# SBUF layout of the HGRN, FFN and attention pools, home of attention's small tiles, and the route of the relative-bias table into DRAM

A Trainium2 kernel in Tile, reviewed for correctness before it was run.

## The reference

~~~python
import math
import jax, jax.numpy as jnp
from jax import lax
import numpy as np
D_MODEL = 1024
BATCH = 1
SEQ = 512
DEPTH = 2
N_A = DEPTH // 2
N_B = DEPTH - N_A
HG_HEADS = 8
HG_EXPAND = 128
HG_FDIM = HG_HEADS * HG_EXPAND
HG_HEAD_V = D_MODEL // HG_HEADS
HG_CHUNK = 64
DA_HEADS = 8
DA_HEAD_DIM = D_MODEL // (2 * DA_HEADS)
DA_V_DIM = 2 * DA_HEAD_DIM
DA_QDIM = DA_HEADS * 2 * DA_HEAD_DIM
DA_VDIM_TOTAL = DA_HEADS * DA_V_DIM
Q_BLOCK = 128
REL_BUCKETS = 32
REL_MAX_DIST = 128
D_FF = 2816
CONV_W = 3
EPS = 1e-6
kernel_name = 'yoco_hgrn2_diffattn_convffn'
def rmsnorm(x, g):
    x32 = x.astype(jnp.float32)
    y = x32 * lax.rsqrt(jnp.mean(x32 * x32, axis=-1, keepdims=True) + EPS)
    return (y * g.astype(jnp.float32)).astype(x.dtype)
def hgrn2_mixer(h, w_in, w_out, g_norm, lb):
    B, T, _ = h.shape
    proj = h @ w_in
    q, f, i, g = jnp.split(proj, [HG_FDIM, 2 * HG_FDIM, 3 * HG_FDIM], axis=-1)
    q = jax.nn.silu(q)
    log_f = jnp.logaddexp(jnp.log(lb), jnp.log1p(-lb) + jax.nn.log_sigmoid(f.astype(jnp.float32)))
    k = -jnp.expm1(log_f)
    nc = T // HG_CHUNK
    def chunks(a, hd):
        return a.reshape(B, nc, HG_CHUNK, HG_HEADS, hd).swapaxes(0, 1)
    xs = (chunks(q, HG_EXPAND), chunks(k, HG_EXPAND), chunks(i, HG_HEAD_V), chunks(log_f, HG_EXPAND))
    causal = jnp.tril(jnp.ones((HG_CHUNK, HG_CHUNK), dtype=bool))[None, :, :, None, None]
    def step(S, blk):
        qb, kb, vb, lfb = blk
        b = jnp.cumsum(lfb, axis=1)
        b_last = b[:, -1]
        o_inter = jnp.einsum('bthk,bhkv->bthv', qb * jnp.exp(b), S)
        rel = jnp.where(causal, b[:, :, None] - b[:, None, :], -jnp.inf)
        decay = jnp.exp(rel)
        scores = jnp.einsum('bthk,bshk,btshk->bhts', qb, kb, decay)
        o_intra = jnp.einsum('bhts,bshv->bthv', scores, vb)
        k_dec = kb * jnp.exp(b_last[:, None] - b)
        S_new = jnp.exp(b_last)[..., None] * S + jnp.einsum('bshk,bshv->bhkv', k_dec, vb)
        return S_new, o_inter + o_intra
    S0 = jnp.zeros((B, HG_HEADS, HG_EXPAND, HG_HEAD_V), jnp.float32)
    _, o = lax.scan(step, S0, xs)
    o = o.swapaxes(0, 1).reshape(B, T, HG_HEADS * HG_HEAD_V)
    o = rmsnorm(o, g_norm) * jax.nn.silu(g.astype(jnp.float32))
    return (o @ w_out).astype(h.dtype)
def t5_bucket(rel):
    max_exact = REL_BUCKETS // 2
    n = jnp.maximum(rel, 0)
    log_ratio = jnp.log(jnp.maximum(n, 1).astype(jnp.float32) / max_exact) / math.log(REL_MAX_DIST / max_exact)
    large = jnp.minimum(max_exact + (log_ratio * (REL_BUCKETS - max_exact)).astype(jnp.int32), REL_BUCKETS - 1)
    return jnp.where(n < max_exact, n, large)
def shared_kv(x, kv_norm, kv_w):
    B, T, _ = x.shape
    kv = rmsnorm(x, kv_norm) @ kv_w
    k = kv[..., :DA_QDIM].reshape(B, T, DA_HEADS, 2, DA_HEAD_DIM)
    v = kv[..., DA_QDIM:].reshape(B, T, DA_HEADS, DA_V_DIM)
    return k, v
def diff_attention(h, k, v, w_q, w_o, lam_q1, lam_k1, lam_q2, lam_k2, subln_g, rel_table, lambda_init):
    B, T, _ = h.shape
    q = (h @ w_q).reshape(B, T, DA_HEADS, 2, DA_HEAD_DIM) * (DA_HEAD_DIM ** -0.5)
    f32 = jnp.float32
    lam = (jnp.exp(jnp.sum(lam_q1.astype(f32) * lam_k1.astype(f32)))
           - jnp.exp(jnp.sum(lam_q2.astype(f32) * lam_k2.astype(f32))) + lambda_init)
    nb = T // Q_BLOCK
    q_blocks = q.reshape(B, nb, Q_BLOCK, DA_HEADS, 2, DA_HEAD_DIM).swapaxes(0, 1)
    k_pos = jnp.arange(T, dtype=jnp.int32)
    table = rel_table.astype(f32)
    def block(args):
        qb, bi = args
        q_pos = bi * Q_BLOCK + jnp.arange(Q_BLOCK, dtype=jnp.int32)
        rel = q_pos[:, None] - k_pos[None, :]
        bias = jnp.where((rel >= 0)[..., None], table[t5_bucket(rel)], -jnp.inf)
        bias = jnp.transpose(bias, (2, 0, 1))[None, :, None]
        s = jnp.einsum('bqhcd,bkhcd->bhcqk', qb, k, preferred_element_type=f32) + bias
        p = jax.nn.softmax(s, axis=-1)
        attn = p[:, :, 0] - lam * p[:, :, 1]
        return jnp.einsum('bhqk,bkhv->bqhv', attn, v, preferred_element_type=f32)
    o = lax.map(block, (q_blocks, jnp.arange(nb, dtype=jnp.int32)))
    o = o.swapaxes(0, 1).reshape(B, T, DA_HEADS, DA_V_DIM)
    o = rmsnorm(o, subln_g) * (1.0 - lambda_init)
    return (o.reshape(B, T, DA_VDIM_TOTAL) @ w_o).astype(h.dtype)
def conv_ffn(h, w_up, conv_w, conv_b, w_down):
    u = h @ w_up
    c = u.shape[-1]
    u = lax.conv_general_dilated(
        u, conv_w.reshape(CONV_W, 1, c).astype(u.dtype), window_strides=(1,),
        padding=[(CONV_W - 1, 0)], dimension_numbers=('NWC', 'WIO', 'NWC'),
        feature_group_count=c) + conv_b
    gate, val = jnp.split(u, 2, axis=-1)
    return ((jax.nn.silu(gate) * val) @ w_down).astype(h.dtype)
def setup_inputs(seed: int = 0) -> dict:
    key = jax.random.key(seed)
    ks = jax.random.split(key, 22)
    def nrm(k, shape, scale):
        return jax.random.normal(k, shape, jnp.float32) * scale
    def gain(k, shape):
        return 1.0 + nrm(k, shape, 0.02)
    D = D_MODEL
    return {
        'x': nrm(ks[0], (BATCH, SEQ, D), 1.0),
        'a_w_in': nrm(ks[1], (N_A, D, 3 * HG_FDIM + HG_HEADS * HG_HEAD_V), D ** -0.5),
        'a_w_out': nrm(ks[2], (N_A, HG_HEADS * HG_HEAD_V, D), (HG_HEADS * HG_HEAD_V) ** -0.5),
        'a_gnorm': gain(ks[3], (N_A, HG_HEADS * HG_HEAD_V)),
        'a_lb_logits': nrm(ks[4], (N_A + 1, HG_FDIM), 0.5),
        'b_w_q': nrm(ks[5], (N_B, D, DA_QDIM), D ** -0.5),
        'b_w_o': nrm(ks[6], (N_B, DA_VDIM_TOTAL, D), DA_VDIM_TOTAL ** -0.5),
        'b_lam_q1': nrm(ks[7], (N_B, DA_HEAD_DIM), 0.1),
        'b_lam_k1': nrm(ks[8], (N_B, DA_HEAD_DIM), 0.1),
        'b_lam_q2': nrm(ks[9], (N_B, DA_HEAD_DIM), 0.1),
        'b_lam_k2': nrm(ks[10], (N_B, DA_HEAD_DIM), 0.1),
        'b_subln': gain(ks[11], (N_B, DA_V_DIM)),
        'kv_norm': gain(ks[12], (D,)),
        'kv_w': nrm(ks[13], (D, DA_QDIM + DA_VDIM_TOTAL), D ** -0.5),
        'rel_table': nrm(ks[14], (REL_BUCKETS, DA_HEADS), 0.5),
        'norm_mix': gain(ks[15], (DEPTH, D)),
        'norm_ffn': gain(ks[16], (DEPTH, D)),
        'ffn_w_up': nrm(ks[17], (DEPTH, D, 2 * D_FF), D ** -0.5),
        'ffn_conv_w': nrm(ks[18], (DEPTH, CONV_W, 2 * D_FF), CONV_W ** -0.5),
        'ffn_conv_b': nrm(ks[19], (DEPTH, 2 * D_FF), 0.02),
        'ffn_w_down': nrm(ks[20], (DEPTH, D_FF, D), D_FF ** -0.5),
        'final_norm': gain(ks[21], (D,)),
    }
def reference(x, a_w_in, a_w_out, a_gnorm, a_lb_logits, b_w_q, b_w_o, b_lam_q1, b_lam_k1,
              b_lam_q2, b_lam_k2, b_subln, kv_norm, kv_w, rel_table, norm_mix, norm_ffn,
              ffn_w_up, ffn_conv_w, ffn_conv_b, ffn_w_down, final_norm):
    lbs = jnp.cumsum(jax.nn.softmax(a_lb_logits.astype(jnp.float32), axis=0), axis=0)
    k_shared = None
    v_shared = None
    for li in range(DEPTH):
        if li == N_A:
            k_shared, v_shared = shared_kv(x, kv_norm, kv_w)
        h = rmsnorm(x, norm_mix[li])
        if li < N_A:
            x = x + hgrn2_mixer(h, a_w_in[li], a_w_out[li], a_gnorm[li], lbs[li])
        else:
            j = li - N_A
            lambda_init = 0.8 - 0.6 * math.exp(-0.3 * li)
            x = x + diff_attention(h, k_shared, v_shared, b_w_q[j], b_w_o[j], b_lam_q1[j], b_lam_k1[j],
                                   b_lam_q2[j], b_lam_k2[j], b_subln[j], rel_table, lambda_init)
        x = x + conv_ffn(rmsnorm(x, norm_ffn[li]), ffn_w_up[li], ffn_conv_w[li], ffn_conv_b[li], ffn_w_down[li])
    return rmsnorm(x, final_norm)
_drawn_inputs = setup_inputs
def setup_inputs(seed=0):
    import zlib
    import numpy as np
    out = dict(_drawn_inputs(seed))
    spreads = {}
    factors = {'a_gnorm': 4.178,
     'b_lam_k1': 24.272,
     'b_lam_q2': 21.912,
     'b_lam_k2': 33.955,
     'b_subln': 24.53,
     'kv_norm': 4.083,
     'norm_ffn': 2.907,
     'final_norm': 7.537,
     'b_lam_q1': 8.0,
     'ffn_conv_b': 2.777}
    for name, (base, spread) in spreads.items():
        noise = np.random.default_rng([zlib.crc32(name.encode()), seed]).standard_normal(out[name].shape)
        drawn = base * np.exp(spread * noise) if base else spread * noise
        out[name] = __import__('jax').numpy.asarray(drawn.astype(out[name].dtype))
    for name, factor in factors.items():
        out[name] = (out[name] * factor).astype(out[name].dtype)
    return out
~~~

## The kernel before

This version passed the check below.

Parts that the change does not touch are left out, as marked.

~~~python
import math
from collections import deque
from contextlib import ExitStack
import numpy as np
import concourse.bass as bass
import concourse.tile as tile
from concourse import mybir
from concourse._compat import with_exitstack
F32 = mybir.dt.float32
F32R = mybir.dt.float32r
I32 = mybir.dt.int32
AF = mybir.ActivationFunctionType
ALU = mybir.AluOpType
AX = mybir.AxisListType
PSUM = bass.MemoryType.PSUM
P = 128
T = 512
D = 1024
KD = D // P
NH = 8
DFF = 2816
KF = DFF // P
EPS = 1e-6
KB, QB = 6, 3
ORDERED = {mybir.EngineType.PE, mybir.EngineType.DVE, mybir.EngineType.Activation, mybir.EngineType.Pool}
U0, U1, U2, U3 = 8, 2, 3, 1
PIECES = {0: 1, 1: 3, 3: 6, 6: 8}
WARM = 8
class Trunk:
    def __init__(self, tc, a, o):
        self.tc, self.nc, self.a, self.o = tc, tc.nc, a, o
    def enter(self, ctx):
        tc = self.tc
        self.cp = ctx.enter_context(tc.tile_pool(name="const", bufs=1))
        self.wp = ctx.enter_context(tc.tile_pool(name="weights", bufs=3))
        self.xp = ctx.enter_context(tc.tile_pool(name="xsplit", bufs=2 * KD))
        self.sp = ctx.enter_context(tc.tile_pool(name="small", bufs=2))
        self.dp = ctx.enter_context(tc.tile_pool(name="scratch", bufs=1, space=bass.MemoryType.DRAM))
    def const(self, shape, name, src=None, dt=F32):
        t = self.cp.tile(shape, dt, tag=name, name=name)
        if src is not None:
            self.nc.sync.dma_start(t, src)
        return t
    def split(self, x, hi, lo, gain=None):
# ... lines 45 to 52 left out
    def x_split(self, n, g, pool=None):
        pool = pool or self.xp
        g = None if g is None else self.gain(g, n)
        hi = pool.tile([P, T], F32R, tag="xs", name=f"xh{n}", bufs=2 * KD)
        lo = pool.tile([P, T], F32R, tag="xs", name=f"xl{n}", bufs=2 * KD)
        self.split(self.x[n], hi, lo, g)
        return hi, lo
    def stage(self, src, width=1024, gain=None, k0=0, cols=P):
        st = self.wp.tile([P, 1024], F32, tag="wst", name="wst", bufs=3)
        dst = st[:, :width]
        if len(src.shape) == 3:
            dst = dst.rearrange("p (n k) -> p n k", n=src.shape[1])
        self.nc.sync.dma_start(dst, src)
        if gain is not None:
            n = width // cols
            w = st[:, :width].rearrange("p (k c) -> p k c", k=n)
            g = self.gains[:, gain, k0:k0 + n].unsqueeze(2).broadcast_to([P, n, cols])
            self.nc.gpsimd.tensor_tensor(w, w, g, ALU.mult)
        return st
    def weight_tiles(self):
        return (self.wp.tile([P, 1024], F32R, tag="whi", name="whi"),
                self.wp.tile([P, 1024], F32R, tag="wlo", name="wlo"))
    def weight_split(self, st, width=1024):
        hi, lo = self.weight_tiles()
        self.split(st[:, :width], hi[:, :width], lo[:, :width])
        return hi, lo
    def weights(self, src, width=1024):
# ... lines 80 to 85 left out
    def banks(self, ctx, name, **tags):
        self.ps = ctx.enter_context(self.tc.tile_pool(name=f"ps_{name}", bufs=1, space=PSUM, reuse_waits="tile"))
        self.tags = tags
    def bank(self, tag="mm"):
        n, size = self.tags[tag]
        return self.ps.tile([P, size * T], F32, tag=tag, name=tag, bufs=n)
# ... lines 92 to 104 left out
    def norm_steps(self, acc, name, tag):
        got = []
        return (lambda: got.append(self.sums(acc, tag)),
                lambda: got.append(self.rstd(got[0], name, tag))), got
    def sq_add(self, acc, x, first, now=True):
# ... lines 110 to 113 left out
        sq = self.sp.tile([P, T], F32, tag="sq", name="sq", bufs=2)
# ... lines 115 to 117 left out
    def rsqrt_steps(self, out, ms, n):
        v, sp = self.nc.vector, self.sp
        def tmp(dt=F32):
            return sp.tile([P, 4], dt, tag="rs", name="rs", bufs=18)[:, :n]
# ... lines 122 to 134 left out
    def rsqrt(self, out, ms, n):
        for step in self.rsqrt_steps(out, ms, n):
            step()
    def sums(self, acc, tag, chunks=range(4)):
        ss = self.bank(tag)
        for c in chunks:
            self.nc.tensor.matmul(ss[:, c:c + 1], acc[:, c * P:(c + 1) * P], self.ones[:, 0:1], start=True, stop=True)
        return ss
    def by_column(self, out, col):
        self.nc.tensor.transpose(out, col.broadcast_to([P, P]), self.ident)
    def rstd(self, ss, name, tag, n=D):
        nc, sp = self.nc, self.sp
        ms = sp.tile([P, 4], F32, tag="rms", name=f"rms_{name}")
        nc.vector.tensor_scalar(ms, ss[:, 0:4], 1.0 / n, EPS, ALU.mult, ALU.add)
        rc = sp.tile([P, 4], F32, tag="rcol", name=f"rcol_{name}")
# ... lines 150 to 153 left out
        rb = sp.tile([P, T], F32, tag="rbc", name=f"rbc_{name}")
        nc.scalar.copy(rb, rb_ps)
        return rb, rc
    def setup(self):
        nc, a = self.nc, self.a
        nc.scalar.preload_act_table_set("sigmoid_and_others")
        self.gains = self.cp.tile([P, 7, KD], F32, tag="gains", name="gains")
        nc.sync.dma_start(self.gains, a["gains"])
        self.x = [self.const([P, T], f"x{n}") for n in range(KD)]
        self.ones = self.const([P, P], "ones")
        nc.gpsimd.memset(self.ones, 1.0)
    def setup_rest(self):
        nc, a = self.nc, self.a
        pk = self.cp.tile([P, 497], F32, tag="pack", name="pack")
# ... lines 168 to 173 left out
        self.mask = self.cp.tile([P, 144], I32, tag="mask", name="mask")
# ... lines 175 to 177 left out
    def begin(self, xs, acc, f_ps, q_ps):
        tc, nc, a = self.tc, self.nc, self.a
        v, s, pool = nc.vector, nc.scalar, nc.gpsimd
        raw = [self.wp.tile([P, 1024], F32, tag="wst", name="wst", bufs=3) for _ in range(2)]
        parts = [self.weight_tiles() for _ in range(2)]
        for k in range(KD):
            nc.sync.dma_start(self.x[k], a["x_t"][k])
            if k in PIECES:
                c = slice(k * P, PIECES[k] * P)
                for i in range(2):
                    nc.sync.dma_start(raw[i][:, c], a["w_fqg"][i][:, c])
        half = KD // 2
        sqs = [self.sp.tile([P, T], F32, tag="sq", name="sq", bufs=2) for _ in range(2)]
        acc2 = self.sp.tile([P, T], F32, tag="res", name="acc2", bufs=1)
# ... lines 192 to 195 left out
        with tc.manual_schedule(engines=ORDERED):
# ... lines 197 to 199 left out
            for k in range(KD):
# ... lines 201 to 211 left out
                elif k < half:
                    sq = self.sp.tile([P, T], F32, tag="rbc", name="sqp")
                    pool.tensor_tensor(sq, self.x[k], self.x[k], ALU.mult)
                    pool.tensor_tensor(acc, acc, sq, ALU.add)
            squares(KD - 1)
            v.tensor_tensor(acc, acc, acc2, ALU.add)
            self.summed = v.tensor_tensor(acc, acc, sqs[(KD - 1) % 2], ALU.add).ins
        with tc.issue_after(self.last[0]), tc.issue_after(self.last[1]):
            self.setup_rest()
    def hgrn(self, xs, acc, on_tile):
        tc, nc, a, sp = self.tc, self.nc, self.a, self.sp
        v, s = nc.vector, nc.scalar
        with ExitStack() as ctx:
            hp = ctx.enter_context(tc.tile_pool(name="hgrn", bufs=1))
            self.banks(ctx, "hgrn", mm=(4, 1), at=(4, 1))
            f_ps, q_ps = self.bank(), self.bank()
            self.begin(xs, acc, f_ps, q_ps)
            rb, rc = self.rstd(self.sums(acc, "at"), "n0", "at")
            dl = hp.tile([P, NH], F32, tag="dl", name="dl")
            v.tensor_tensor(dl, self.lbl[:, 0], self.lbl[:, 1], ALU.subtract)
            lb = hp.tile([P, NH], F32, tag="lb", name="lb")
            om = hp.tile([P, NH], F32, tag="om", name="om")
            s.activation(lb, dl, AF.Sigmoid)
            s.activation(om, dl, AF.Sigmoid, scale=-1.0)
            scd = [hp.tile([P, 4, P], F32, tag=f"scd{i}", name=f"scd{i}") for i in range(2)]
            sd = [hp.tile([P, 4, 32], F32, tag=f"sd{i}", name=f"sd{i}") for i in range(2)]
            for t in scd + sd:
                nc.gpsimd.memset(t, 0.0)
            oacc = hp.tile([P, T], F32, tag="oacc", name="oacc")
            ys = [(hp.tile([P, T], F32R, tag=f"yh{h}", name=f"yh{h}"),
                   hp.tile([P, T], F32R, tag=f"yl{h}", name=f"yl{h}")) for h in range(NH)]
            def big(tag, name, bufs):
                return hp.tile([P, T], F32, tag=tag, name=name, bufs=bufs)
            def project(n):
                w = self.weights(a["w_fqg"][n])
                ps = self.bank("mm")
                self.proj(ps, w, xs, range(KD))
                return ps
            def values(qt):
                ws = [self.weights(a["w_i"][qt, 0])]
                with tc.issue_after(self.summed):
                    ws.append(self.weights(a["w_i"][qt, 1]))
                vt = hp.tile([P, 4, 256], F32, tag="vt", name="vt", bufs=2)
# ... lines 255 to 264 left out
            def prep(h, f_ps, q_ps):
# ... lines 266 to 271 left out
                F = big("F", "F", 1)
# ... lines 273 to 279 left out
                r1 = hp.tile([P, 10, P], F32, tag="r1", name="r1", bufs=2)
                by4 = lambda t: t.rearrange("p (n i) -> p i n", i=4)
                v.tensor_tensor(r1[:, 0:4], by4(qe), by4(sq), ALU.mult)
                F4 = by4(F)
                v.tensor_tensor(r1[:, 4:6], r1[:, 1:3], F4[:, 1:3], ALU.mult)
                v.tensor_tensor(r1[:, 7], r1[:, 3], F4[:, 3], ALU.mult)
                v.tensor_tensor(r1[:, 6], r1[:, 5], F4[:, 1], ALU.mult)
                v.tensor_tensor(r1[:, 9], r1[:, 7], F4[:, 2], ALU.mult)
                v.tensor_tensor(r1[:, 8], r1[:, 9], F4[:, 1], ALU.mult)
                suf = hp.tile([P, 2, P], F32, tag="suf", name="suf")
                tot = hp.tile([P, P], F32, tag="tot", name="tot")
# ... lines 291 to 299 left out
                r2 = hp.tile([P, 7, 32, 4], F32, tag="r2", name="r2", bufs=1)
                n16 = lambda t: t.rearrange("p (n i) -> p i n", i=4)
                v.tensor_tensor(r2[:, 0:4, :, 0], n16(r1[:, 0]), n16(F4[:, 0]), ALU.mult)
                for o_, ty in ((1, 4), (2, 6), (3, 8)):
                    v.tensor_tensor(r2[:, 0:4, :, o_], n16(r1[:, ty]), n16(F4[:, 0]), ALU.mult)
                t4 = n16(tot)
                bc4 = lambda t: t.unsqueeze(len(t.shape)).broadcast_to(list(t.shape) + [4])
                v.tensor_tensor(r2[:, 4:6], r2[:, 2:4], bc4(t4[:, 1:3]), ALU.mult)
                v.tensor_tensor(r2[:, 6], r2[:, 5], bc4(t4[:, 1]), ALU.mult)
                su2 = hp.tile([P, 2, 32], F32, tag="su2", name="su2")
                tot16 = hp.tile([P, 32], F32, tag="tot16", name="tot16")
# ... lines 311 to 325 left out
                while b < 128:
                    n = T // (2 * b)
                    tv = tt.rearrange("p (n h) -> p h n", h=2)
                    half = lambda t: t.rearrange("p (n h o) -> p h n o", h=2, o=b)
                    bcb = lambda t: t.unsqueeze(2).broadcast_to([P, n, b])
                    qn, kn = big("Q", f"q{2 * b}", QB), big("K", f"k{2 * b}", KB)
                    s.copy(half(qn)[:, 0], half(qs[b])[:, 0])
# ... lines 333 to 335 left out
                    tn = hp.tile([P, n], F32, tag=f"tot{2 * b}", name=f"tot{2 * b}")
                    v.tensor_tensor(tn, tv[:, 0], tv[:, 1], ALU.mult)
                    b, tt = 2 * b, tn
                    qs[b], ks[b] = qn, kn
                return r1, r2, qs, ks, tt
            def intra(h, vt, r1, r2, qs, ks, tt):
                mm = nc.tensor.matmul
                pa = self.bank("at")
                for bk in range(16):
                    c, g = bk // 4, bk % 4
                    st = slice(32 * bk, 32 * bk + 32)
                    row = slice(32 * g, 32 * g + 32)
                    mm(pa[row, c * P:c * P + 80], ks[1][:, st], r1[:, :, 8 * bk:8 * bk + 8],
                       start=True, stop=True, tile_position=(0, 32 * g))
                    mm(pa[row, c * P + 80:c * P + 128], ks[4][:, st], r2[:, 1:7, 2 * bk:2 * bk + 2, :],
                       start=True, stop=True, tile_position=(0, 32 * g))
                pb = self.bank("at")
# ... lines 353 to 369 left out
                kt = hp.tile([P, 3 * P], F32, tag="kt", name="kt")
# ... lines 371 to 374 left out
                S = hp.tile([P, 3, P], F32, tag="S", name="S")
# ... lines 376 to 387 left out
                def put(dst, m, src):
                    m = m.unsqueeze(1).broadcast_to([P, 4] + list(m.shape)[1:])
                    v.copy_predicated(dst, m, src)
                put(sdv[:, :, 0:4], m1[:, 0:4], p1[:, :, 0:4])
# ... lines 392 to 394 left out
                for n in range(2):
                    put(sd16[:, :, 1:4, n], m2[:, 0:3, n], p2[:, :, 0:3, n])
                    put(sd16[:, :, 2:4, n], m2[:, 3:5, n], p2[:, :, 3:5, n])
                    put(sd16[:, :, 3, n], m2[:, 5, n], p2[:, :, 5, n])
                m16 = mk[:, 128:144].unsqueeze(1).broadcast_to([P, 4, 16])
                v.copy_predicated(sdt[:, :, 16:32], m16, pb[:, 0:64].rearrange("p (c o) -> p c o", c=4))
                for g in range(4):
# ... lines 402 to 426 left out
            def readout(h, o, gg):
                y = big("tmp", "y", 4)
                v.scalar_tensor_tensor(y, o, self.gain(6, h), gg, ALU.mult, ALU.mult)
                self.split(y, *ys[h])
            vt, pr, o = {}, {}, {}
            for h in range(NH):
                if h:
                    f_ps, q_ps = project(3 * h), project(3 * h + 1)
                pr[h] = prep(h, f_ps, q_ps)
                if h % 2 == 0:
                    vt[h // 2] = values(h // 2)
                if h:
                    o[h - 1] = keep(h - 1, intra(h - 1, vt[(h - 1) // 2], *pr.pop(h - 1)))
                if h > 1:
                    readout(h - 2, o[h - 2], gate(h - 2, project(3 * h - 4)))
                if h == 2:
                    self.bias_vector()
            gg = [gate(h, project(3 * h + 2)) for h in (NH - 2, NH - 1)]
            readout(NH - 2, o[NH - 2], gg[0])
            o[NH - 1] = keep(NH - 1, intra(NH - 1, vt[3], *pr.pop(NH - 1)))
            readout(NH - 1, o[NH - 1], gg[1])
            steps, got = self.norm_steps(oacc, "o", "at")
            self.residual(a["w_ao"], ys, KD, on_tile, lambda: got[1][0], True, between=steps,
                          extra=[self.bank("at") for _ in range(2)])
    def residual(self, w_src, ys, kt, on_tile, rb=None, late=False, extra=(), between=(), final=None):
        v = self.nc.vector
        def finish(n, ps):
            if rb is not None:
                t = self.sp.tile([P, T], F32, tag="res", name="res", bufs=1)
# ... lines 456 to 461 left out
        if late:
            n0 = 3
            banks = (list(extra) + [self.bank() for _ in range(n0)])[:n0]
            items = [(banks[n], self.weights(w_src[n])) for n in range(n0)]
            self.proj_first(items, ys, kt - 1, between)
            for n in range(n0):
                finish(n, items[n][0])
        for n in range(n0, KD):
            if final is not None and n == KD - 1:
                self.last_tile(w_src[n], ys, kt, *final)
                break
            ps = self.bank()
            for k0 in range(0, kt, 8):
                wd = min(8, kt - k0)
                w = self.weights(w_src[n, :, k0 * P:(k0 + wd) * P], wd * P) + (k0,)
                self.proj(ps, w, ys, range(k0, k0 + wd), 0, kt - 1)
            finish(n, ps)
    def last_tile(self, w_src, ys, kt, acc, out):
        nc, v, sp = self.nc, self.nc.vector, self.sp
        ws = []
        for k0 in range(0, kt, 8):
# ... lines 483 to 487 left out
        sq = [sp.tile([P, T], F32, tag="sq", name="sq", bufs=2) for _ in range(2)]
        def product(half, ks):
            for k in ks:
                hi, lo = ws[k // 8]
                c = slice(k % 8 * P, k % 8 * P + P)
                self.mm3(ps[half][:, :256], (hi[:, c], lo[:, c]), (ys[k][0][:, t[half]], ys[k][1][:, t[half]]),
                         k == 0, k == kt - 1)
        def scaled(n, c):
# ... lines 496 to 501 left out
        def tmp(dt=F32):
            return sp.tile([P, 4], dt, tag="rs", name="rs", bufs=18)[:, :2]
        def sums(src, half):
            return self.sums(src, "mm", (2 * half, 2 * half + 1))[:, 2 * half:2 * half + 2]
        def factor(half):
            ss = sums(sq[half], half)
            ms, mh, i = tmp(), tmp(), tmp(I32)
            v.scalar_tensor_tensor(ms, ss, 1.0 / D, before[half], ALU.mult, ALU.add)
# ... lines 510 to 528 left out
        def finish(half, rb):
            by_pool = (KD - 2, KD - 1) if half else (KD - 3, KD - 2, KD - 1)
            rs = sp.tile([P, T], F32, tag="rbc", name="rbc_fin")
            nc.scalar.copy(rs[:, :256], rb[1][:, :256])
            y = [self.xp.tile([P, 2, 256], F32, tag="xs", name="fin", bufs=2 * KD) for _ in range(KD // 2)]
            for n in by_pool:
                nc.gpsimd.tensor_tensor(y[n // 2][:, n % 2], xg[n][:, t[half]], rs[:, :256], ALU.mult)
            for n in range(by_pool[0]):
                v.tensor_tensor(y[n // 2][:, n % 2], xg[n][:, t[half]], rb[0][:, :256], ALU.mult)
            queues = (nc.sync, nc.scalar if half else nc.sync)
            for n in range(0, KD, 2):
                queues[n // 2 % 2].dma_start(out[n:n + 2, :, t[half]].rearrange("n p t -> p n t"), y[n // 2])
        with self.tc.manual_schedule(engines=ORDERED):
            xg = [self.xp.tile([P, T], F32, tag="xs", name="xg", bufs=2 * KD) for _ in range(KD)]
# ... lines 543 to 548 left out
            for half in range(2):
                v.tensor_scalar(before[half], sums(acc, half), 1.0 / D, EPS, ALU.mult, ALU.add)
            r = factor(0)
            product(1, range(4, kt - 6))
            rb = spread(r)
            finish(0, rb)
            product(1, range(kt - 6, kt))
            squares(1)
            finish(1, spread(factor(1)))
    def ffn(self, layer, xs, acc, on_tile, final=None):
        tc, nc, a = self.tc, self.nc, self.a
        v, s = nc.vector, nc.scalar
        with ExitStack() as ctx:
            fp = ctx.enter_context(tc.tile_pool(name=f"ffn{layer}", bufs=1, reuse_waits="tile"))
            self.banks(ctx, f"ffn{layer}", mm=(8, 1))
            us = [fp.tile([P, T + 2], F32, tag=f"u{i}", name=f"u{i}") for i in range(3)]
            for u in us:
                nc.gpsimd.memset(u[:, 0:2], 0.0)
            hid = [(fp.tile([P, T], F32R, tag=f"hh{j}", name=f"hh{j}"),
                    fp.tile([P, T], F32R, tag=f"hl{j}", name=f"hl{j}")) for j in range(KF)]
            count = 0
            def conv(ps, n):
                nonlocal count
                u = us[count % 3]
                count += 1
                w = lambda i: self.cw[:, layer, i, n:n + 1]
                v.tensor_tensor(u[:, 2:], ps, rb, ALU.mult)
                c = fp.tile([P, T], F32, tag="c", name="c", bufs=3)
                s.activation(c, u[:, 2:], AF.Identity, bias=self.cb[:, layer, n:n + 1], scale=w(2))
                v.scalar_tensor_tensor(c, u[:, 1:T + 1], w(1), c, ALU.mult, ALU.add)
                v.scalar_tensor_tensor(c, u[:, 0:T], w(0), c, ALU.mult, ALU.add)
                return c
            def pair(j, pg, pv):
                cg = conv(pg, j)
                s.activation(cg, cg, AF.Silu)
                cv = conv(pv, KF + j)
                v.tensor_tensor(cv, cv, cg, ALU.mult)
                self.split(cv, *hid[j])
            up = a["w_up"][layer]
            first = [(self.bank("mm"), self.weights(up[n])) for n in range(3)]
# ... lines 589 to 594 left out
            pair(1, first[2][0], ps3)
            for j in range(2, KF):
                pp = []
                for n in (2 * j, 2 * j + 1):
                    ps = self.bank("mm")
                    self.proj(ps, self.weights(up[n]), xs, range(KD))
                    pp.append(ps)
                pair(j, *pp)
            self.residual(a["w_down"][layer], hid, KF, on_tile, final=final)
    def bias_vector(self):
        nc, a = self.nc, self.a
        tab = self.sp.tile([P, T], F32, tag="sq", name="btab", bufs=2)
        nc.scalar.dma_start(tab[0:32, 0:NH + 384], a["rel"])
        u = self.sp.tile([P, T], F32, tag="sq", name="bvec", bufs=2)
        nc.scalar.dma_start(u[0:NH, 0:384], a["c_far"])
        ps = self.bank("at")
        nc.tensor.matmul(ps[:NH, :384], tab[0:32, 0:NH], tab[0:32, NH:NH + 384], start=True, stop=True)
        nc.vector.tensor_tensor(u[0:NH, 0:384], u[0:NH, 0:384], ps[:NH, :384], ALU.subtract)
        self.bdram = self.dp.tile([NH, P, 383], F32, tag="bdram", name="bdram")
        nc.sync.dma_start(self.bdram, u[0:NH, 0:383].unsqueeze(1).broadcast_to([NH, P, 383]))
    def attention(self, xkv, acc, on_tile):
        tc, nc, a = self.tc, self.nc, self.a
        v, s = nc.vector, nc.scalar
        mm = nc.tensor.matmul
        with ExitStack() as ctx:
            ap = ctx.enter_context(tc.tile_pool(name="attn", bufs=2, reuse_waits="tile"))
            self.banks(ctx, "attn", mm=(2, 1), sc=(4, 1), tp=(1, 1), po=(1, 1))
            def minus_lambda():
                lm = ap.tile([64, 4], F32, tag="lm", name="lm", bufs=1)
                nc.sync.dma_start(lm, a["lam"])
                pr = ap.tile([64, 2], F32, tag="lmp", name="lmp", bufs=1)
                v.tensor_tensor(pr, lm[:, 0:4:2], lm[:, 1:4:2], ALU.mult)
                pl = self.bank("mm")
                mm(pl[:, 0:2], self.ones[0:64, :], pr, start=True, stop=True)
                e = ap.tile([P, 2], F32, tag="lme", name="lme", bufs=1)
                s.activation(e, pl[:, 0:2], AF.Exp)
                d = ap.tile([P, 1], F32, tag="lmd", name="lmd", bufs=1)
                v.tensor_tensor(d, e[:, 1:2], e[:, 0:1], ALU.subtract)
                lam = ap.tile([P, 1], F32, tag="lam", name="lam", bufs=1)
                v.tensor_scalar(lam, d, -LAMBDA_INIT, None, ALU.add)
                return lam
            nbs = {}
            def bias(h0):
                nb = nbs[h0 // 2] = ap.tile([P, 2, T], F32, tag="nb", name="nb")
                nc.gpsimd.memset(nb[:, :, 0:256], 0.0)
                rows = self.bdram[h0:h0 + 2]
                nc.sync.dma_start(nb[:, :, 256:T], bass.AP(rows.tensor, rows.offset + P - 1,
                                                           [[382, P], [P * 383, 2], [1, 256]]))
            class Load:
                def __init__(me, src, gain=None, k0=0, cols=P):
                    me.src, me.gain, me.k0, me.cols = src, gain, k0, cols
                def stage(me):
                    me.st = self.stage(me.src, 1024, me.gain, me.k0, me.cols)
                def high(me):
                    me.w = self.weight_tiles()
                    s.copy(me.w[0], me.st)
                def low(me):
                    v.tensor_tensor(me.w[1], me.st, me.w[0].bitcast(F32), ALU.subtract)
            half = KD // 2
            def out_load(m, k0):
                return Load(a["w_o"][2 * m:2 * m + 2, :, k0 * P:(k0 + half) * P].rearrange("n p k -> p n k"))
            K = [[Load(a["w_kq"][2 * h], 2)] for h in range(NH)]
            Q = [[Load(a["w_kq"][2 * h + 1], 3)] for h in range(NH)]
            V = [[Load(a["w_v"][p, hf], 2, 4 * hf, 256) for hf in range(2)] for p in range(NH // 2)]
            O = [[out_load(m, k0) for m in range(KD // 2)] for k0 in (0, half)]
            order = [*K[0], *Q[0], *K[1], *V[0], *Q[1]]
            for p in range(1, NH // 2):
                order += [*K[2 * p], *Q[2 * p], *K[2 * p + 1], *Q[2 * p + 1], *V[p]]
            order += O[0] + O[1]
# ... lines 664 to 688 left out
            ys = [(ap.tile([P, T], F32R, tag=f"yh{h}", name=f"yh{h}", bufs=1),
                   ap.tile([P, T], F32R, tag=f"yl{h}", name=f"yl{h}", bufs=1)) for h in range(NH)]
            lam = minus_lambda()
            bias(0)
            side, chain = deque(), deque()
# ... lines 694 to 699 left out
            kls = [ap.tile([P, 2, T], F32R, tag=f"kl{i}", name=f"kl{i}", bufs=1) for i in range(2)]
# ... lines 701 to 704 left out
            def evac(ps, scale=1.0):
                t = ap.tile([P, T], F32, tag="kq", name="kq")
                v.scalar_tensor_tensor(t, ps, scale, rb, ALU.mult, ALU.mult)
                return t
            def queries(h, ps):
                q = evac(ps, -0.125)
                t = qs[h] = ap.tile([P, 2, T], F32R, tag="qs", name="qs")
# ... lines 712 to 716 left out
            def keys(h, ps):
                k = evac(ps)
                hi = ap.tile([P, 2, T], F32R, tag="kh", name="kh")
# ... lines 720 to 738 left out
            def values(p, js):
                if js[0] == 0:
                    for load in V[p]:
                        take(load)
                    vs[p] = ap.tile([P, 4, 256], F32, tag="vt", name="vt")
# ... lines 744 to 760 left out
            def out_product(m):
                w = take(O[0][m])
                for n in (2 * m, 2 * m + 1):
                    ps = self.bank()
                    for k in range(half):
                        self.proj(ps, w + (-(n % 2) * half,), ys, [k], 0, half - 1)
                        if k == half - 1:
                            add(n, ps)
# ... lines 769 to 772 left out
            def late_product(m):
                w = take(O[1][m])
                for n in (2 * m, 2 * m + 1):
                    late.append((self.bank("mm" if m else "sc"), w + (half - n % 2 * half,)))
                    for k in range(half, KD - 1):
                        self.proj(*late[n], ys, [k], half, KD - 1)
                        yield n % 2 * half + k - half
            def pair(p):
# ... lines 781 to 785 left out
            def products():
# ... lines 787 to 789 left out
                yield from values(0, (2, 3))
                for p in range(1, NH // 2):
                    yield from pair(p)
                for m in range(KD // 2):
# ... lines 794 to 797 left out
            def units(n, most=1):
                for _ in range(n):
                    k = next(work, None)
                    if k is None:
                        return
                    if k in (1, 2):
                        stage_next()
                    some(most)
            blocks, heads = {}, {}
            def scores(b):
                h, i = divmod(b, 4)
                if i == 0:
                    heads[h] = [ap.tile([P, 2, 4], F32, tag="sums", name="sums"),
                                ap.tile([P, 4], F32, tag="r0", name="r0"),
                                ap.tile([P, 4], F32, tag="oms", name="oms")]
                n = (i + 1) * P
                oi = slice(i * P, n)
                sc = [self.bank("sc")[:, :n] for c in range(2)]
                st = ap.tile([P, 2], F32, tag="stat", name="stat", bufs=4)
                pt = ap.tile([P, 2, T], F32, tag="p", name="p")
                for c in range(2):
                    mm(sc[c], qs[h][:, c, oi], ks[h][0][:, c, 0:n], start=True, stop=False)
                    mm(sc[c], qs[h][:, c, oi], ks[h][1][:, c, 0:n], start=False, stop=True)
                for c in range(2):
                    v.tensor_tensor_reduce(sc[c], sc[c], nbs[h // 2][:, h % 2, T - n:], 1.0, 3e38, ALU.add, ALU.min,
                                           st[:, c:c + 1])
                blocks[b] = pt
                def powers():
                    for c in range(2):
                        s.activation(pt[:, c, :n], sc[c], AF.Exp, bias=st[:, c:c + 1], scale=-1.0,
                                     accum_out=heads[h][0][:, c, i:i + 1])
                return powers
            def weigh(b):
                h, i = divmod(b, 4)
                n = (i + 1) * P
                sums, r0 = heads[h][:2]
                pt = blocks.pop(b)
                r1 = ap.tile([P, 2], F32, tag="r1", name="r1", bufs=4)
                v.reciprocal(r1[:, 0:1], sums[:, 1, i:i + 1])
                v.reciprocal(r0[:, i:i + 1], sums[:, 0, i:i + 1])
                v.scalar_tensor_tensor(r1[:, 1:2], sums[:, 0, i:i + 1], r1[:, 0:1], lam, ALU.mult, ALU.mult)
                at = blocks[b] = ap.tile([P, T], F32, tag="at", name="at")
                v.scalar_tensor_tensor(at[:, :n], pt[:, 1, :n], r1[:, 1:2], pt[:, 0, :n], ALU.mult, ALU.add)
            def turn(b):
                n = (b % 4 + 1) * P
                at = blocks.pop(b)
                tp = self.bank("tp")
                for j in range(b % 4 + 1):
                    nc.tensor.transpose(tp[:, j * P:(j + 1) * P], at[:, j * P:(j + 1) * P], self.ident)
                aT = blocks[b] = ap.tile([P, T], F32, tag="aT", name="aT")
                s.copy(aT[:, :n], tp[:, :n])
            def gather(b):
                h, i = divmod(b, 4)
                aT = blocks.pop(b)
                sums, r0, ms = heads[h][:3]
                if i == 0:
                    heads[h].append(self.bank("po"))
                po = heads[h][3]
                oi = slice(i * P, (i + 1) * P)
                for j in range(i + 1):
                    mm(po[:, oi], aT[:, j * P:(j + 1) * P], vs[h // 2][:, j, (h % 2) * P:(h % 2 + 1) * P],
                       start=(j == 0), stop=(j == i))
                sq = self.sp.tile([P, T], F32, tag="sq", name="sq", bufs=2)
                s.activation(sq[:, :P], po[:, oi], AF.Square, scale=r0[:, i:i + 1], accum_out=ms[:, i:i + 1])
            def close(h):
                sums, r0, ms, po = heads.pop(h)
                o = ap.tile([P, T], F32, tag="o", name="o")
                me = ap.tile([P, 4], F32, tag="ome", name="ome")
                r = ap.tile([P, 4], F32, tag="or", name="or")
                by_token = o.rearrange("p (i x) -> p i x", i=4)
                def turn_back():
                    tp = self.bank("tp")
                    for i in range(4):
                        oi = slice(i * P, (i + 1) * P)
                        nc.tensor.transpose(tp[:, oi], o[:, oi], self.ident)
                    hi, lo = ys[h]
                    s.activation(hi, tp, AF.Identity, scale=self.subg2)
                    v.scalar_tensor_tensor(lo, tp, self.subg2, hi.bitcast(F32), ALU.mult, ALU.subtract)
                s.copy(o, po)
                chain.append(lambda: v.tensor_scalar(me, ms, 1.0 / P, EPS, ALU.mult, ALU.add))
                chain.extend(self.rsqrt_steps(r, me, 4))
                chain.append(lambda: v.tensor_tensor(r, r, r0, ALU.mult))
                chain.append(lambda: v.tensor_tensor(by_token, by_token, r.unsqueeze(2).broadcast_to([P, 4, P]),
                                                     ALU.mult))
                return turn_back
            with tc.manual_schedule(engines=ORDERED):
# ... lines 884 to 895 left out
                units(U0 - 4)
                for b in range(-2, 4 * NH):
                    h, i = divmod(b + 2, 4)
                    if h < NH:
                        if i == 0 and h % 2 == 1 and h < NH - 1:
                            bias(h + 1)
                        powers = scores(b + 2)
                    else:
                        powers = lambda: None
                    units(U1, 0)
                    if 0 <= b + 1 < 4 * NH:
                        weigh(b + 1)
                    if b < 0:
# ... lines 909 to 926 left out
                for _ in range(3):
                    split_next()
                    units(2)
                while side or chain:
                    some()
                back()
                units(1000)
                for n in range(KD):
                    if n < len(late):
                        ps, w = late[n]
                        self.proj(ps, w, ys, [KD - 1], half)
                    else:
                        if n % 2 == 0:
                            w = take(O[1][n // 2])
                        ps = self.bank("sc")
                        self.proj(ps, w[:2] + (half - n % 2 * half,), ys, range(half, KD), half)
                    add(n, ps)
                    if n % 2:
# ... lines 945 to 949 left out
LAMBDA_INIT = 0.8 - 0.6 * math.exp(-0.3 * 1)
def build(tc, a, o, stop=None):
    nc = tc.nc
    with ExitStack() as ctx:
# ... lines 954 to 956 left out
        def stage(g):
            acc = t.sp.tile([P, T], F32, tag="acc", name="acc")
            xs = []
            due = []
            def on_tile(n):
# ... lines 962 to 966 left out
                add = t.sq_add(acc, t.x[n], n == 0, False)
                if n == KD - 1 or g is None:
                    add and add()
                elif add:
# ... lines 971 to 973 left out
        def dump():
            for n in range(KD):
                nc.sync.dma_start(o["out_t"][n], t.x[n])
        nxt = stage(1)
        t.hgrn(xs, acc, nxt[2])
# ... lines 979 to 1015 left out
def t5_buckets():
# ... lines 1017 to 1023 left out
    for y in range(384):
        if rel[y] >= 0:
            hot[bucket[y], y] += 1
            hot[31, y] -= 1
    far = np.broadcast_to(np.where(rel >= 0, 0, 1e30).astype(np.float32), (NH, 384))
    return hot, np.ascontiguousarray(far)
def pack(i):
# ... lines 1031 to 1035 left out
    d = {
# ... lines 1037 to 1042 left out
        "pack": np.concatenate([
            np.eye(P, dtype=np.float32), columns(i["a_lb_logits"][0]), columns(i["a_lb_logits"][1]),
            i["ffn_conv_w"].reshape(2, 3, 2 * KF, P).transpose(3, 0, 1, 2).reshape(P, -1),
            i["ffn_conv_b"].reshape(2, 2 * KF, P).transpose(2, 0, 1).reshape(P, -1),
            i["b_subln"][0].reshape(P, 1)], 1),
        "rel": np.concatenate([i["rel_table"], hot], 1),
        "lam": np.stack([i[k][0] for k in ("b_lam_q1", "b_lam_k1", "b_lam_q2", "b_lam_k2")], 1),
        "w_up": np.stack([by_tile(w).reshape(2, KF, P, D).transpose(1, 0, 2, 3).reshape(2 * KF, P, D)
                          for w in i["ffn_w_up"]]),
# ... lines 1052 to 1059 left out
def kernel(**inputs):
# ... lines 1061 to 1064 left out
    a = {k[3:-5]: nc.dram_tensor(k, v.shape, mybir.dt.from_np(v.dtype), kind="ExternalInput").ap()
         for k, v in arrays.items()}
    out = nc.dram_tensor("out_0_dram", (KD, P, T), F32, kind="ExternalOutput").ap()
# ... lines 1068 to 1073 left out
~~~

## The change

The change rearranges which tiles share SBUF addresses from one phase to the next, so that a new phase waits less on tiles the previous phase still reads. The large `ys` and `hid` tiles come first in their pools. Attention's tiny statistics tiles and the lambda tiles move into the permanent `small` pool, with a pad of `FILL` columns in `lm`, so that the attention tiles shown are whole multiples of 2 KiB. The bias vector is written to DRAM once and then replicated 128 times by a DRAM-to-DRAM copy instead of being read 128 times from eight SBUF partitions.

~~~diff
--- before.py
+++ after.py
@@ -25,8 +25,9 @@
 ORDERED = {mybir.EngineType.PE, mybir.EngineType.DVE, mybir.EngineType.Activation, mybir.EngineType.Pool}
 U0, U1, U2, U3 = 8, 2, 3, 1
 PIECES = {0: 1, 1: 3, 3: 6, 6: 8}
 WARM = 8
+FILL = 152
 class Trunk:
     def __init__(self, tc, a, o):
         self.tc, self.nc, self.a, self.o = tc, tc.nc, a, o
     def enter(self, ctx):
@@ -223,8 +224,10 @@
         v, s = nc.vector, nc.scalar
         with ExitStack() as ctx:
             hp = ctx.enter_context(tc.tile_pool(name="hgrn", bufs=1))
             self.banks(ctx, "hgrn", mm=(4, 1), at=(4, 1))
+            ys = [(hp.tile([P, T], F32R, tag=f"yh{h}", name=f"yh{h}"),
+                   hp.tile([P, T], F32R, tag=f"yl{h}", name=f"yl{h}")) for h in range(NH)]
             f_ps, q_ps = self.bank(), self.bank()
             self.begin(xs, acc, f_ps, q_ps)
             rb, rc = self.rstd(self.sums(acc, "at"), "n0", "at")
             dl = hp.tile([P, NH], F32, tag="dl", name="dl")
@@ -237,10 +240,8 @@
             sd = [hp.tile([P, 4, 32], F32, tag=f"sd{i}", name=f"sd{i}") for i in range(2)]
             for t in scd + sd:
                 nc.gpsimd.memset(t, 0.0)
             oacc = hp.tile([P, T], F32, tag="oacc", name="oacc")
-            ys = [(hp.tile([P, T], F32R, tag=f"yh{h}", name=f"yh{h}"),
-                   hp.tile([P, T], F32R, tag=f"yl{h}", name=f"yl{h}")) for h in range(NH)]
             def big(tag, name, bufs):
                 return hp.tile([P, T], F32, tag=tag, name=name, bufs=bufs)
             def project(n):
                 w = self.weights(a["w_fqg"][n])
@@ -560,13 +561,13 @@
         v, s = nc.vector, nc.scalar
         with ExitStack() as ctx:
             fp = ctx.enter_context(tc.tile_pool(name=f"ffn{layer}", bufs=1, reuse_waits="tile"))
             self.banks(ctx, f"ffn{layer}", mm=(8, 1))
+            hid = [(fp.tile([P, T], F32R, tag=f"hh{j}", name=f"hh{j}"),
+                    fp.tile([P, T], F32R, tag=f"hl{j}", name=f"hl{j}")) for j in range(KF)]
             us = [fp.tile([P, T + 2], F32, tag=f"u{i}", name=f"u{i}") for i in range(3)]
             for u in us:
                 nc.gpsimd.memset(u[:, 0:2], 0.0)
-            hid = [(fp.tile([P, T], F32R, tag=f"hh{j}", name=f"hh{j}"),
-                    fp.tile([P, T], F32R, tag=f"hl{j}", name=f"hl{j}")) for j in range(KF)]
             count = 0
             def conv(ps, n):
                 nonlocal count
                 u = us[count % 3]
@@ -609,29 +610,31 @@
         nc.scalar.dma_start(u[0:NH, 0:384], a["c_far"])
         ps = self.bank("at")
         nc.tensor.matmul(ps[:NH, :384], tab[0:32, 0:NH], tab[0:32, NH:NH + 384], start=True, stop=True)
         nc.vector.tensor_tensor(u[0:NH, 0:384], u[0:NH, 0:384], ps[:NH, :384], ALU.subtract)
+        once = self.dp.tile([NH, 383], F32, tag="bonce", name="bonce")
+        nc.sync.dma_start(once, u[0:NH, 0:383])
         self.bdram = self.dp.tile([NH, P, 383], F32, tag="bdram", name="bdram")
-        nc.sync.dma_start(self.bdram, u[0:NH, 0:383].unsqueeze(1).broadcast_to([NH, P, 383]))
+        nc.sync.dma_start(self.bdram, once.unsqueeze(1).broadcast_to([NH, P, 383]))
     def attention(self, xkv, acc, on_tile):
         tc, nc, a = self.tc, self.nc, self.a
         v, s = nc.vector, nc.scalar
         mm = nc.tensor.matmul
         with ExitStack() as ctx:
             ap = ctx.enter_context(tc.tile_pool(name="attn", bufs=2, reuse_waits="tile"))
             self.banks(ctx, "attn", mm=(2, 1), sc=(4, 1), tp=(1, 1), po=(1, 1))
             def minus_lambda():
-                lm = ap.tile([64, 4], F32, tag="lm", name="lm", bufs=1)
+                lm = self.sp.tile([64, 4 + FILL], F32, tag="lm", name="lm", bufs=1)[:, :4]
                 nc.sync.dma_start(lm, a["lam"])
-                pr = ap.tile([64, 2], F32, tag="lmp", name="lmp", bufs=1)
+                pr = self.sp.tile([64, 2], F32, tag="lmp", name="lmp", bufs=1)
                 v.tensor_tensor(pr, lm[:, 0:4:2], lm[:, 1:4:2], ALU.mult)
                 pl = self.bank("mm")
                 mm(pl[:, 0:2], self.ones[0:64, :], pr, start=True, stop=True)
-                e = ap.tile([P, 2], F32, tag="lme", name="lme", bufs=1)
+                e = self.sp.tile([P, 2], F32, tag="lme", name="lme", bufs=1)
                 s.activation(e, pl[:, 0:2], AF.Exp)
-                d = ap.tile([P, 1], F32, tag="lmd", name="lmd", bufs=1)
+                d = self.sp.tile([P, 1], F32, tag="lmd", name="lmd", bufs=1)
                 v.tensor_tensor(d, e[:, 1:2], e[:, 0:1], ALU.subtract)
-                lam = ap.tile([P, 1], F32, tag="lam", name="lam", bufs=1)
+                lam = self.sp.tile([P, 1], F32, tag="lam", name="lam", bufs=1)
                 v.tensor_scalar(lam, d, -LAMBDA_INIT, None, ALU.add)
                 return lam
             nbs = {}
             def bias(h0):
@@ -806,15 +809,15 @@
             blocks, heads = {}, {}
             def scores(b):
                 h, i = divmod(b, 4)
                 if i == 0:
-                    heads[h] = [ap.tile([P, 2, 4], F32, tag="sums", name="sums"),
-                                ap.tile([P, 4], F32, tag="r0", name="r0"),
-                                ap.tile([P, 4], F32, tag="oms", name="oms")]
+                    heads[h] = [self.sp.tile([P, 2, 4], F32, tag="sums", name="sums"),
+                                self.sp.tile([P, 4], F32, tag="r0", name="r0"),
+                                self.sp.tile([P, 4], F32, tag="oms", name="oms")]
                 n = (i + 1) * P
                 oi = slice(i * P, n)
                 sc = [self.bank("sc")[:, :n] for c in range(2)]
-                st = ap.tile([P, 2], F32, tag="stat", name="stat", bufs=4)
+                st = self.sp.tile([P, 2], F32, tag="stat", name="stat", bufs=4)
                 pt = ap.tile([P, 2, T], F32, tag="p", name="p")
                 for c in range(2):
                     mm(sc[c], qs[h][:, c, oi], ks[h][0][:, c, 0:n], start=True, stop=False)
                     mm(sc[c], qs[h][:, c, oi], ks[h][1][:, c, 0:n], start=False, stop=True)
@@ -831,9 +834,9 @@
                 h, i = divmod(b, 4)
                 n = (i + 1) * P
                 sums, r0 = heads[h][:2]
                 pt = blocks.pop(b)
-                r1 = ap.tile([P, 2], F32, tag="r1", name="r1", bufs=4)
+                r1 = self.sp.tile([P, 2], F32, tag="r1", name="r1", bufs=4)
                 v.reciprocal(r1[:, 0:1], sums[:, 1, i:i + 1])
                 v.reciprocal(r0[:, i:i + 1], sums[:, 0, i:i + 1])
                 v.scalar_tensor_tensor(r1[:, 1:2], sums[:, 0, i:i + 1], r1[:, 0:1], lam, ALU.mult, ALU.mult)
                 at = blocks[b] = ap.tile([P, T], F32, tag="at", name="at")
@@ -861,10 +864,10 @@
                 s.activation(sq[:, :P], po[:, oi], AF.Square, scale=r0[:, i:i + 1], accum_out=ms[:, i:i + 1])
             def close(h):
                 sums, r0, ms, po = heads.pop(h)
                 o = ap.tile([P, T], F32, tag="o", name="o")
-                me = ap.tile([P, 4], F32, tag="ome", name="ome")
-                r = ap.tile([P, 4], F32, tag="or", name="or")
+                me = self.sp.tile([P, 4], F32, tag="ome", name="ome")
+                r = self.sp.tile([P, 4], F32, tag="or", name="or")
                 by_token = o.rearrange("p (i x) -> p i x", i=4)
                 def turn_back():
                     tp = self.bank("tp")
                     for i in range(4):
~~~

## The check

The check is the build for the chip, then a run in the instruction-level simulator with its race detector on. The run must end, and the outputs must be finite and agree with the reference within bounds. The ways it can end:

A. it passes
B. a data race: two accesses to the same memory (SBUF, PSUM or DRAM) that nothing orders, a PSUM bank conflict among them
C. a semaphore race: a wait that different increments can meet, or an increment or clear that is not ordered with a wait and can change what the wait sees
D. deadlock or hang: instructions wait on each other for ever, whether the build finds the cycle, the simulator stops, or the run times out
E. NaN or inf turns up in an output or on the way
F. wrong values: finite, but they differ from the reference by more than the check allows
G. a read of memory that was never written or still holds another tile's data, or an access out of bounds
H. the build refuses the kernel: no space, an operand or instruction that the hardware rules do not allow, or a check of the builder such as low-precision accumulation
I. the chip stops the program with an error

## The review, before the run

**SBUF space (least trusted).** The moved tiles now stay reserved through all phases. Counting 32 B per small slot:
- `lm` is (4+152)·4 = 624, so 640.
- `lmp`, `lme`, `lmd` and `lam` take 128.
- `sums`, `r0`, `oms`, `ome` and `or`, two each, take 320.
- `stat` and `r1`, four each, take 256.

The `small` pool therefore grows by 1344 B. The permanent pools in the visible code come to about 19.7 K const, 36,864 weights, 32,768 xsplit and 15,040 small, or about 104.4 K. With the growth this is about 105.8 K.

The Trainium skill's page "SBUF — State Buffer" leaves about 208 KiB (212,992 B) per partition after the descriptor scratch, so about 107.2 K remain for a phase pool.
- FFN needs `hid` 44·2048 = 90,112, `us` 3·2080 = 6,240 and `c` 6,144. That is 102,496 and fits with about 4.7 K over.
- Attention's visible tiles are 65,536 plus `ys` 32,768, or 98,304, and fit.
- HGRN's visible tiles are about 95.8 K. The gate and output tiles are in lines left out; two tags of two 2 KiB slots would bring it to about 104 K. It fits, but the margin cannot be closed exactly.

**Moved `tile()` calls.** `ys` before `begin` and `hid` before `us` change tag order only. A slot is taken at the first write, and those writes stay where they were. `us` now lies at 90,112–96,352 of the FFN pool. In layer 1 this should fall on late attention tags such as `aT` and `o`, whose last readers precede the final products. Every cross-pool wait points at an earlier phase, so no cycle arises. `hid` on top of `ys` is harmless: the first hidden tile needs a norm over all of x, which needs the residual that reads `ys`.

**Moved small tiles.** The default `bufs` of `small` and of `attn` are both 2, and explicit counts are kept (`stat` 4, `r1` 4, lambda tiles 1). Per-head rotation of `sums`, `r0` and `oms` is unchanged, as is the instruction order inside `manual_schedule`. `small` already serves `sq` and `rs` inside that block without `reuse_waits="tile"`. None of the new tags appears among the visible `small` tags (`sq`, `rs`, `rms`, `rcol`, `rbc`, `res`, `acc`). HGRN's own `r1` is in another pool.

**Earlier lambda.** Without the overlay on FFN memory, `minus_lambda` can start sooner. Its matmul still takes `self.bank("mm")` from attention's PSUM pool, so it waits for FFN's banks as before. Under the old order `lm` lay on `us[0]`, so it could already run before the FFN residual ended.

**Padding columns.** `[:, :4]` is cut at once. The DMA writes those four columns and the multiply reads only those. The 152 fill columns are never read.

**DRAM staging.** `nc.sync.dma_start(once, u[0:NH, 0:383])` writes 8×383. The next DMA reads exactly that as strides 383, 0, 1. The Trainium skill's page "DMA: Bandwidth & Descriptors" says that sharing a queue does not order a dependent DMA; it needs the first one's completion semaphore. `once` is a pool tile, so the read-after-write is tracked and the wait is generated. `bdram` to `nb` already relies on this kind of tracking.

The destination names each element once; only the source repeats. Rows are 1,532 B. With 1,024 of them over eight engines, that is about 128 descriptors per engine, far below the 65,535 limit.

**Bias read.** `bass.AP(rows.tensor, rows.offset + P - 1, ...)` carries the tile's own offset, so a second DRAM tag does not shift it. The index reaches at most 127+255 = 382 within a row.

**API.** `once.unsqueeze(1)` is called on the tile itself, as `r.unsqueeze(2)` already is.

**Numerics.** No arithmetic, dtype or operand start partition changes; the bias values are copied bit for bit.

Chances: A 88%, B 2%, C 0.5%, D 3%, E 0.5%, F 1%, G 1%, H 3.5%, I 0.5%.

Forecast: A

## The result

The version passed the check. It also gave the right result on a Trainium2 chip.

## Which parts matter

Each of these was run through the same check:

- the change without its part at lines 567 to 614 (from `hid = [(fp.tile([P, T], F32R, tag=f"hh{j}", name=f"hh{j}"),`) of the kernel before: passed the check
- the change without its part at lines 623 to 633 (from `lm = ap.tile([64, 4], F32, tag="lm", name="lm", bufs=1)`) of the kernel before: passed the check
- the change without its part at lines 810 to 816 (from `heads[h] = [ap.tile([P, 2, 4], F32, tag="sums", name="sums"),`) of the kernel before: passed the check

## Why

The arithmetic is untouched. What moves is where tiles live and how one table reaches DRAM, so the risks are space, reuse of slots, and one new DMA after a DMA.

**The staged bias table.** `nc.sync.dma_start(once, u[0:NH, 0:383])` writes what `nc.sync.dma_start(self.bdram, once.unsqueeze(1).broadcast_to([NH, P, 383]))` reads. Sharing the sync queue does not order them. `once` comes from the pool `self.dp`, so Tile sees the read after the write and must place a wait on the first DMA's completion. The race detector found nothing; the wait itself is not printed. The same bytes kept outside Tile's tracking, relying on queue order, could have been read stale (not run). Source and destination shapes agree: strides 383, 0, 1 over 8 × 128 × 383, with only the source repeating. The later hand-built read steps 382 per partition, so it moves one element earlier in each next row of 383; it reaches the last element, 127 + 255 = 382, in row 0 and stays within the row in all the others. Leaving out lines 567 to 614 restores the direct 128-fold write from `u`, and that passed too, so the check accepts either route.

**Small tiles in the permanent pool.** Both pools default to two slots, and the explicit counts came along: `stat` and `r1` keep `bufs=4`, the lambda tiles `bufs=1`. The slot counts per tag are as before (the pools differ in `reuse_waits="tile"`, which `small` does not set), and none of the new tags matches a visible tag of `small`. Reusing `rms` as a tag for the tiles with two slots would have made unrelated tiles compete for slots inside `manual_schedule`, where a wait on a later instruction of the same engine cannot be met (not run). The run without lines 623 to 633 puts the lambda tiles back in `ap`; the run without lines 810 to 816 puts back `sums`, `r0`, `oms` and `stat`. Both passed, so for these tiles either home is right.

**The pad.** `[:, :4]` trims `lm` at once, so the DMA fills and the multiply reads the same four columns; the rest is never read. The visible tags of `small` came to 15,040 B before and grow by 1,344 B, which is 16,384 B, eight times 2 KiB. That fits `FILL = 152` as an alignment pad. Correctness does not rest on it: in the run without lines 623 to 633 the padded tile was absent.

**Moved lists.** Calling `tile()` earlier for `ys` and `hid` changes addresses, not first writes. In layer 0 a hidden tile may land where `ys` lay. Its value passes through `v.tensor_tensor(u[:, 2:], ps, rb, ALU.mult)`, whose `rb` needs the norm of every `x`, hence every residual product that reads `ys`. Tile also tracks the reuse. A pool wait of this kind points from a later phase to an earlier one, so by itself it closes no cycle, and the check found no deadlock.

**Space.** The visible tiles of the permanent pools come to 105,728 B, about 105.7 K, of roughly 208 KiB (212,992 B). FFN's visible tiles take 102,496 B and leave about 4.7 K. HGRN cannot be summed from the lines shown; the successful build settles that it fits.

**Not settled.** No run isolates the `ys` move or the moves of `r1`, `ome` and `or`. Taken by its line range, the 567-to-614 run keeps the early `hid` list and restores the later one under the same tags, so it does not test the old order by itself. Whether any part saves time is not shown.

## On a chip

This version also gave the right result on a Trainium2 chip, so little stays open for the inputs used. A stale read between dependent DMAs depends on timing by the Trainium skill's page "DMA: Bandwidth & Descriptors", so one good run alone would not prove the order between `once` and `bdram`. That order rests on `once` being a tracked pool tile in the code.

## The review in hindsight

The review forecast A, and it passed. The step that decided it was to separate what changed (addresses, pool, DMA route) from what did not (first writes, slot counts, instruction order). It then closed the one new dependency with "`once` is a pool tile, so the read-after-write is tracked and the wait is generated", and did not lean on the shared sync queue. It also summed the slots with real numbers.

One small flaw lies in the paragraph under The change. It ties the `FILL` pad to making the attention tiles whole multiples of 2 KiB. The pad sits in `lm`, which now lives in `small`. The review held both numbers needed, 15,040 B for `small` and 1,344 B of growth, and did not add them to 16,384 B. The pad rounds the small pool's visible tiles, while moving the little tiles out is what leaves attention's shown tiles at multiples of 2 KiB. This had no bearing on the forecast.

The statement that `us` falls on late attention tags was hedged and remains unchecked. The flat statement that `lm` lay on `us[0]` under the old order is not shown by the code: attention calls `tile()` for its `ys` before `minus_lambda`, so by the order of those calls `lm` would lie past `ys`, on `hid`. This had no bearing on the forecast either. The 3.5% on H was fair, since HGRN's full size depends on lines left out.

## What to carry to other kernels

When tiles move to another pool, compare slot counts per tag and the two pools' options, check the new pool for equal tags, and add the growth to the space of every phase that pool lives through. An earlier `tile()` call does not itself move the first write; look at who last read the bytes it now lies on. When a copy is split into two DMAs, look for the completion wait between them, since a shared queue does not order a read after a write.
